# A change to a kernel

A Trainium2 kernel in Tile. Each change is traced through the code before it is run; then its result is given, and at the end why.

## The inputs

From the reference program:

~~~python
D_MODEL = 1024
BATCH = 1
SEQ = 512
DEPTH = 1
MEM_LEN = 256
ATTN_HEADS = 16
ATTN_KV_HEADS = 4
HEAD_DIM = 64
WINDOW = 128
BLOCK = 128
SSD_EXPAND = 2
D_INNER = SSD_EXPAND * D_MODEL
SSD_HEAD_DIM = 64
SSD_HEADS = D_INNER // SSD_HEAD_DIM
SSD_GROUPS = 8
D_STATE = 128
CONV_K = 5
CHUNK = 128
X_HEADS = 4
X_HEAD_DIM = 128
D_FF = 4 * D_MODEL
EPS = 1e-6
Q_W = ATTN_HEADS * HEAD_DIM
KV_W = ATTN_KV_HEADS * HEAD_DIM
BC_W = SSD_GROUPS * D_STATE
XBC_W = D_INNER + 2 * BC_W
DT_W = 2 * SSD_HEADS
GATE_W = 2 * D_MODEL
OFF_K = Q_W
OFF_V = OFF_K + KV_W
OFF_Z = OFF_V + KV_W
OFF_XBC = OFF_Z + D_INNER
OFF_DT = OFF_XBC + XBC_W
OFF_GATE = OFF_DT + DT_W
D_IN_PROJ = OFF_GATE + GATE_W
CHUNK_2 = 64
ROPE_THETA = 10000.0
A_HEADS = 8
A_DK = 64
A_DV = 64
CONV_K_2 = 4
B_HEADS = 8
B_KV_HEADS = 2
B_HD = 64
IDX_HEADS = 8
IDX_HD = 64
TOPK_MAX = 256
N_GROUPS = 4
EXPERTS_PER_GROUP = 4
N_EXPERTS = N_GROUPS * EXPERTS_PER_GROUP
TOPK_IN_GROUP = 2
D_EXPERT = 256
A_QK_W = A_HEADS * A_DK
def setup_inputs(seed=0):
    out = dict(first_inputs(seed))
    for name, value in second_inputs(seed + 1).items():
        if name != "x":
            out[name + "_2"] = value
    return out
def setup_inputs(seed=0):
    import zlib
    import numpy as np
    out = dict(_drawn_inputs(seed))
    spreads = {}
    factors = {'attn_sink': 7.432,
     'conv_b': 2.708,
     'd_skip': 3.666,
     'norm_cross': 5.583,
     'norm_mem': 5.48,
     'b_gate_2': 5.098,
     'a_norm_g_2': 3.445,
     'b_router_group_2': 27.217,
     'b_router_expert_2': 12.046,
     'final_norm_g_2': 8.0,
     'norm_ffn': 3.907,
     'norm2_g_2': 3.138}
    for name, (base, spread) in spreads.items():
        noise = np.random.default_rng([zlib.crc32(name.encode()), seed]).standard_normal(out[name].shape)
        drawn = base * np.exp(spread * noise) if base else spread * noise
        out[name] = jnp.asarray(drawn.astype(out[name].dtype))
    for name, factor in factors.items():
        out[name] = (out[name] * factor).astype(out[name].dtype)
    return out
~~~

## The kernel

This version passes the check below. Parts that the changes do not touch are left out, as marked.

~~~python
import math
from contextlib import ExitStack
import numpy as np
import concourse.bass as bass
import concourse.tile as tile
from concourse import mybir
F32 = mybir.dt.float32
F32R = mybir.dt.float32r
BF16 = mybir.dt.bfloat16
I32 = mybir.dt.int32
AF = mybir.ActivationFunctionType
OP = mybir.AluOpType
AX = mybir.AxisListType
PSUM = bass.MemoryType.PSUM
DRAM = bass.MemoryType.DRAM
EPS = 1e-6
NEG = -1.0e30
OFF_K, OFF_V, OFF_Z, OFF_XBC = 1024, 1280, 1536, 3584
OFF_DT, OFF_GATE = 7680, 7744
def _units_b(w, cols):
    K = w.shape[0]
    kt = K // 128
    return np.ascontiguousarray(
        np.stack([w[:, c].reshape(kt, 128, 128).transpose(1, 0, 2) for c in cols]))
def _blk(c0, n=128):
    return slice(c0, c0 + n)
def host_arrays(inp):
# ... lines 28 to 32 left out
    def units_a(w, C=256, kt=4):
        K, N = w.shape
        return np.ascontiguousarray(
            w.reshape(K // (128 * kt), kt, 128, N // C, C).transpose(3, 0, 2, 1, 4))
    def units_bt(w, kt=8):
        K, N = w.shape
        return np.ascontiguousarray(
            w.reshape(K // (128 * kt), kt, 128, N // 128, 128).transpose(3, 0, 2, 1, 4))
# ... lines 41 to 102 left out
    same = (i[:, None] // 64) == (i[None, :] // 64)
# ... lines 104 to 119 left out
    c3[:, 384:448] = np.tile(128 * np.arange(16), 4)[None, :]
# ... lines 121 to 142 left out
class Emit:
    def __init__(self, tc, a, out, dbg=None, stop=None):
        self.tc, self.a, self.out = tc, a, out
        self.nc = tc.nc
        self.dbg = dbg or {}
        self.stop = stop
        self.wn = 0
        self.wpool = 0
    def run(self):
        with ExitStack() as ctx:
            P = lambda n, b: self.pool(ctx, n, b)
# ... lines 154 to 159 left out
            self.dp = ctx.enter_context(self.tc.tile_pool(name="d", bufs=1, space=DRAM))
# ... lines 161 to 168 left out
    def pool(self, stack, n, b):
        return stack.enter_context(self.tc.tile_pool(name=n, bufs=b, reuse_waits="tile"))
    def psum(self, stack, n, mm, sa, sm):
        self.mm, self.sa, self.sm = (stack.enter_context(self.tc.tile_pool(name=f"{t}{n}", bufs=b, space=PSUM, reuse_waits="tile"))
                                     for t, b in (("mm", mm), ("sa", sa), ("sm", sm)))
# ... lines 174 to 203 left out
    def ck(self, name):
        if self.stop == name:
            raise Stop()
    def dump(self, name, ap_out_fn):
        if name in self.dbg:
            ap_out_fn(self.dbg[name])
    def G(self, name, shape=(128, 512), dt=F32):
        return self.g2.tile(list(shape), dt, tag="g", name=name)
    def A(self, name, shape=(128, 4, 512), dt=F32R):
        return self.ap8.tile(list(shape), dt, tag="a8", name=name)
    def S(self, name, w, dt=F32, p=128):
        return self.sp.tile([p, w], dt, tag="s", name=name)
    def PM(self, name="mm"):
        return self.mm.tile([128, 512], F32, tag="mm", name=name)
    def I(self, name, shape=(128, 512), dt=F32):
        return self.gi.tile(list(shape), dt, tag="gi", name=name)
    def PA(self, name="sa"):
        return self.sa.tile([128, 512], F32, tag="sa", name=name)
    def PS(self, name="sm"):
        return self.sm.tile([128, 512], F32, tag="sm", name=name)
    def load_w(self, src, kt, C):
# ... lines 225 to 227 left out
        raw = self.wraw.tile([128, kt, C], F32, tag="raw", name="wr")
        nc.sync.dma_start(raw, src)
        w.hi = self.whi.tile([128, kt, C], F32R, tag="hi", name="wh")
        w.lo = self.wlo.tile([128, kt, C], F32R, tag="lo", name="wl")
# ... lines 232 to 234 left out
        e.tensor_tensor(w.lo, raw, w.hi.bitcast(F32), op=OP.subtract)
        return w
    def mm3(self, out, lh, ll, rh, rl, start, stop, skip=False):
        mm = self.nc.tensor.matmul
        mm(out, lh, rh, start=start, stop=False, skip_group_check=skip)
        mm(out, lh, rl, start=False, stop=False, skip_group_check=skip)
        mm(out, ll, rh, start=False, stop=stop, skip_group_check=skip)
    def proj_b(self, ps, units, act, halves=False):
# ... lines 243 to 260 left out
    def proj_a(self, banks, units, act):
        n = sum(u.kt for u in units)
        k = 0
        for u in units:
            for t in range(2 * len(banks)):
                d = banks[t // 2][:, (t % 2) * 256:(t % 2 + 1) * 256]
                for j in range(u.kt):
                    ah, al = act(k + j, t)
                    self.mm3(d, ah, al, u.hi[:, j, :], u.lo[:, j, :],
                             k + j == 0 and t % 2 == 0, k + j == n - 1 and t % 2 == 1, True)
            k += u.kt
    def split(self, hi, lo, src, scale=None):
        nc = self.nc
        if scale is None:
            nc.scalar.copy(hi, src)
            nc.vector.tensor_sub(lo, src, hi.bitcast(F32))
        else:
            nc.scalar.activation(hi, src, AF.Copy, scale=scale)
            nc.vector.scalar_tensor_tensor(lo, src, scale, hi.bitcast(F32), op0=OP.mult, op1=OP.subtract)
    def bcast_row(self, dst, src, n):
        self.nc.sync.dma_start(dst, bass.AP(tensor=src.tensor, offset=src.offset, ap=[[0, 128], [1, n]]))
    def rstd(self, out, ss, n, eps=EPS):
        nc = self.nc
        w = out.shape[-1]
        nc.gpsimd.tensor_scalar(ss, ss, 1.0 / n, eps, op0=OP.mult, op1=OP.add)
        nc.gpsimd.tensor_tensor(out, ss, self.mhalf[:out.shape[0], :1].to_broadcast([out.shape[0], w]), op=OP.pow)
    def rsqrt(self, v, eps, scale=1.0, tile=None):
        nc = self.nc
        w = v.shape[-1]
        tile = tile or self.S
        x, y, t = tile("nx", w), tile("ny", w), tile("nt", w)
        nc.vector.tensor_scalar(x, v, scale, eps, op0=OP.mult, op1=OP.add)
# ... lines 293 to 301 left out
        gB = [self.G("gB") for _ in range(2)]
        for i in range(2):
            self.bcast_row(gB[i], self.a[gname][512 * i:512 * i + 512], 512)
        hi = [self.A("hTh", (128, 4, 512)) for _ in range(2)]
        lo = [self.A("hTl", (128, 4, 512)) for _ in range(2)]
        def step(t, x):
            ss, r = self.S("ss", 1), self.S("r", 1)
            nc.scalar.activation(self.G("sq", (128, 1024), BF16), x, AF.Square, accum_out=ss)
            self.rstd(r, ss, 1024)
            for h in range(2):
                xn = self.G("xn")
                nc.vector.scalar_tensor_tensor(xn, x[:, 512 * h:512 * h + 512], r, gB[h], op0=OP.mult, op1=OP.mult)
                ps = self.PS("tr")
                for j in range(4):
                    nc.tensor.transpose(ps[:, j * 128:(j + 1) * 128], xn[:, j * 128:(j + 1) * 128], self.ident)
                pv = ps.rearrange("p (k t) -> p k t", k=4)
                self.split(hi[h][:, :, t * 128:(t + 1) * 128], lo[h][:, :, t * 128:(t + 1) * 128], pv)
        return (step, lambda k: (hi[k // 4][:, k % 4, :], lo[k // 4][:, k % 4, :]),
                lambda k, t: (hi[k // 4][:, k % 4, t * 128:(t + 1) * 128], lo[k // 4][:, k % 4, t * 128:(t + 1) * 128]))
    def consts(self):
        nc, a = self.nc, self.a
        c = self.c0.tile([128, 768], F32, name="consts")
        nc.sync.dma_start(c, a["consts"])
        self.ident, self.MU, self.ML = c[:, 0:128], c[:, 128:256], c[:, 256:384]
        self.Elast, self.Efirst = c[:, 384:512], c[:, 512:640]
        self.mhalf = self.c0.tile([128, 1], F32, name="mhalf")
        nc.vector.memset(self.mhalf, -0.5)
    def consts1(self):
        nc, a = self.nc, self.a
        v = self.cp.tile([128, 160 + 32 + 16 + 16 + 32 + 2], F32, name="vecs")
# ... lines 332 to 344 left out
    def load_x(self, name="x"):
        t = [self.A("x", (128, 2, 1024), F32) for _ in range(2)]
        for i in range(4):
            self.nc.sync.dma_start(t[i // 2][:, i % 2, :], self.a[name][i * 128:(i + 1) * 128, :])
        return [t[i // 2][:, i % 2, :] for i in range(4)]
# ... lines 350 to 352 left out
        xs = self.load_x()
# ... lines 354 to 365 left out
        xs = self.w_out("w_out", self.mB, 0.5)
# ... lines 367 to 375 left out
    def wb(self, i):
        return self.load_w(self.a["win_b"][i], 8, 128)
    def attn_in(self):
# ... lines 379 to 391 left out
        self.v = [self.cp.tile([128, 2, 256], F32, name=f"v{i}") for i in range(2)]
        ps = [self.PM() for _ in range(2)]
# ... lines 394 to 397 left out
    def attention(self):
# ... lines 399 to 407 left out
        for i in range(8):
# ... lines 409 to 413 left out
            for hf in range(2):
# ... lines 415 to 425 left out
                for b in range(4):
                    k0, k1 = max(0, b - 1) * 128, min(4, b + 2) * 128
                    L = k1 - k0
# ... lines 429 to 475 left out
    def dt_section(self):
        nc, a = self.nc, self.a
        ps = self.PM()
        self.proj_b(ps, [self.wb(10)], self.hB)
        R = slice(0, 64)
# ... lines 481 to 484 left out
        nc.scalar.activation(x, ps[R], AF.Identity, bias=self.dtb_col)
# ... lines 486 to 499 left out
        self.csd = self.dp.tile([64, 512], F32, name="csd")
# ... lines 501 to 507 left out
        T = self.cp.tile([128, 5, 256], F32, name="dtT")
# ... lines 509 to 521 left out
        self.ncs = self.cp.tile([128, 4, 32], F32, name="ncs")
# ... lines 523 to 525 left out
    def gates1(self, f0, f1):
        nc = self.nc
        if f0 == 0:
            self.gt1 = self.dp.tile([16, 128, 512], F32, name="gt1")
        for f in range(f0, f1):
            pg = self.PM()
            self.proj_b(pg, [self.wb(43 + f)], self.hB)
            ta = self.I("ta")
            nc.scalar.activation(ta, pg, AF.Tanh, scale=0.5)
            nc.sync.dma_start(self.gt1[f], ta)
    def branch_a(self):
        nc, a = self.nc, self.a
        atB = lambda k: (self.atH[k // 4][:, k % 4, :], self.atL[k // 4][:, k % 4, :])
        self.ma = self.dp.tile([8, 128, 512], F32, name="ma")
        for f in range(8):
            ta = self.I("ta")
            nc.sync.dma_start(ta, self.gt1[f])
            pa = self.PM()
            self.proj_b(pa, [self.load_w(a["w_ab"][f, 0], 8, 128)], atB)
            nc.vector.scalar_tensor_tensor(ta, ta, 1.0, pa, op0=OP.add, op1=OP.mult)
            nc.sync.dma_start(self.ma[f], ta)
    def conv(self, ps, ct, ntap, first, silu_scale=True):
        nc = self.nc
        o = self.I("cv")
        nc.scalar.activation(o, ps, AF.Identity, bias=self.cb(ct), scale=self.cw(ct, 2))
# ... lines 551 to 569 left out
        ps = [self.PM() for _ in range(2)]
# ... lines 571 to 579 left out
    def ssd_p1(self, g, inp):
        nc, a = self.nc, self.a
        (BT, CT, X0, X1), zs = inp
        H = slice(4 * g, 4 * g + 4)
# ... lines 584 to 593 left out
        ps = self.PA("bt")
# ... lines 595 to 598 left out
        ps = self.PA("cb")
        for c in range(4):
            nc.tensor.matmul(ps[:, ts[c]], BT[:, ts[c]], CT[:, ts[c]], start=True, stop=True)
        CB = self.G("CB", (128, 4, 128))
        nc.scalar.copy(CB, ps.rearrange("p (c l) -> p c l", c=4))
        D = []
# ... lines 605 to 613 left out
        ys = [self.G("y") for _ in range(2)]
# ... lines 615 to 652 left out
    def ssd_p2(self, g, st, yh, yl, j0):
        nc = self.nc
        CT, zs, pv, ys = st
        H = slice(4 * g, 4 * g + 4)
# ... lines 657 to 756 left out
    def add_units(self, xs, src, nk, act, scale=1.0, last=True, then=None):
# ... lines 758 to 768 left out
        U = [[self.load_w(src[i, h], 4, 256) for h in range(nk)] for i in range(n, 4)]
        step = then() if then else None
        w = 1024 - 256 * n
        for t in range(4):
# ... lines 773 to 782 left out
            if step:
                step(t, xs[t])
    def w_out(self, name, act, scale):
        xs = self.load_x()
        self.add_units(xs, self.a[name], 2, act, scale, then=self.then("norm_cross"))
        self.dump_x("x1", xs)
        return xs
    def then(self, gname):
        def go():
            step, self.nB, _ = self.norm_T(gname)
            return step
        return go
    def cross_mem(self):
        nc, a = self.nc, self.a
        gB = [self.G("gB") for _ in range(2)]
# ... lines 798 to 803 left out
        hT = [[self.G("mT", (128, 2, 256), F32R) for _ in range(2)] for _ in range(4)]
# ... lines 805 to 820 left out
    def cross_keys(self):
        a, hT = self.a, self.mT
        mB = lambda k: tuple(z[:, k % 2, :] for z in hT[k // 2])
        self.mA = lambda k, t: tuple(z[:, k % 2, t * 128:(t + 1) * 128] for z in hT[k // 2])
        self.xk = [[self.G("xk", (128, 2, 256), F32R) for _ in range(2)] for _ in range(2)]
        for f in range(4):
            ps = self.PA()
            self.proj_b(ps[:, :256], [self.load_w(a["w_xk"][f, 0], 8, 128)], mB)
            hi, lo = (z[:, f % 2, :] for z in self.xk[f // 2])
            self.split(hi, lo, ps[:, :256])
    def cross_values(self):
        a = self.a
        self.xv = [[self.G("xv", (128, 2, 256), F32R) for _ in range(2)] for _ in range(2)]
        for n in range(2):
            ps = self.PA()
            self.proj_a([ps], [self.load_w(a["w_xv"][n, h], 4, 256) for h in range(2)], self.mA)
            self.split(self.xv[n][0], self.xv[n][1], ps.rearrange("p (t c) -> p t c", t=2))
    def cross(self, xs):
        nc, a = self.nc, self.a
        hB = self.nB
        oh = self.A("oh")
        ol = self.A("ol")
        sc = float(np.float32(128.0 ** -0.5))
        def scores(h):
# ... lines 845 to 852 left out
            P = [self.G("P", (128, 2, 256)) for _ in range(2)]
# ... lines 854 to 882 left out
        P = scores(0)
        for h in range(4):
            nxt = scores(h + 1) if h < 3 else None
            values(h, P)
            P = nxt
# ... lines 888 to 893 left out
        def up(c):
            uh, ul = self.A("uh"), self.A("ul")
            for j in range(4):
                ps = self.PM()
                self.proj_b(ps, [self.load_w(a["w_up"][4 * c + j, 0], 8, 128)], hB, c == 0 and j < 2)
                r = self.G("r")
                nc.scalar.activation(r, ps, AF.Relu)
                nc.vector.scalar_tensor_tensor(r, ps, 0.0, r, op0=OP.max, op1=OP.mult)
                nc.scalar.copy(uh[:, j, :], r)
                nc.gpsimd.tensor_tensor(ul[:, j, :], r, uh[:, j, :].bitcast(F32), op=OP.subtract)
            return uh, ul
# ... lines 905 to 913 left out
        gB = [self.G("gB") for _ in range(2)]
        for i in range(2):
            self.bcast_row(gB[i], self.a["norm_final"][512 * i:512 * i + 512], 512)
        def step(t, x):
            ss, r = self.S("ss", 1), self.S("r", 1)
            nc.scalar.activation(self.G("sq", (128, 1024), BF16), x, AF.Square, accum_out=ss)
            self.rstd(r, ss, 1024)
            for h in range(2):
                xh = x[:, 512 * h:512 * h + 512]
                nc.vector.scalar_tensor_tensor(xh, xh, r, gB[h], op0=OP.mult, op1=OP.mult)
        return step
    def final_norm(self, xs, gname, out):
        nc = self.nc
        gB = self.A("gB", (128, 1024), F32)
        self.bcast_row(gB, self.a[gname], 1024)
        for t in range(4):
            ss, r = self.S("ss", 1), self.S("r", 1)
            nc.scalar.activation(self.I("sq", (128, 1024), BF16), xs[t], AF.Square, accum_out=ss)
            self.rstd(r, ss, 1024)
            nc.vector.scalar_tensor_tensor(xs[t], xs[t], r, gB, op0=OP.mult, op1=OP.mult)
            nc.sync.dma_start(out[t * 128:(t + 1) * 128, :], xs[t])
    def dump_x(self, name, xs):
        if name in self.dbg:
            for t in range(4):
                self.nc.sync.dma_start(self.dbg[name][t * 128:(t + 1) * 128, :], xs[t])
    def softplus(self, x, e, u, l):
        nc = self.nc
        nc.scalar.activation(e, x, AF.Abs)
        nc.scalar.activation(e, e, AF.Exp, scale=-1.0)
        nc.vector.tensor_scalar(u, e, 1.0, None, op0=OP.add)
        nc.scalar.activation(l, u, AF.Ln)
        nc.vector.scalar_tensor_tensor(e, u, -1.0, e, op0=OP.add, op1=OP.subtract)
        nc.vector.reciprocal(u, u)
        nc.vector.tensor_mul(e, e, u)
        nc.vector.tensor_sub(l, l, e)
        nc.vector.scalar_tensor_tensor(x, x, 0.0, l, op0=OP.max, op1=OP.add)
    def block2(self, xs):
        nc, a = self.nc, self.a
        xd = self.dp.tile([512, 1024], F32, name="xd")
# ... lines 953 to 988 left out
    def consts2(self):
        nc, a = self.nc, self.a
        c = self.cp.tile([128, 544], F32, name="consts2")
# ... lines 992 to 996 left out
        v = self.cp.tile([128, 16 + 48 + 64 + 2], F32, name="vecs2")
# ... lines 998 to 1006 left out
        pos = self.cp.tile([128, 4], I32, name="pos")
# ... lines 1008 to 1013 left out
        T = self.cp.tile([128, 2, 4, 32], F32, name="rope")
# ... lines 1015 to 1033 left out
    def w2b(self, i):
        return self.load_w(self.a["w2_b"][i, 0], 8, 128)
    def proj2a(self, n):
        ps = [self.PM() for _ in range(2)]
        self.proj_a(ps, [self.load_w(self.a["w2_a"][n, h], 4, 256) for h in range(2)], self.hA)
        return ps
    def misc(self):
        nc, a = self.nc, self.a
        ps = self.PM()
        self.proj_b(ps, [self.w2b(0)], self.hB, True)
        raw = self.G("raw")
# ... lines 1045 to 1057 left out
        be = raw[0:8]
        nc.scalar.activation(be, be, AF.Tanh, scale=0.5)
        nc.vector.tensor_scalar(be, be, 0.5, 0.5, op0=OP.mult, op1=OP.add)
        self.gd = self.dp.tile([3, 8, 512], F32, name="gd")
# ... lines 1062 to 1064 left out
        ps = self.PS("mt")
# ... lines 1066 to 1068 left out
        T = self.cp.tile([128, 5, 4, 8], F32, name="cols2")
# ... lines 1070 to 1075 left out
        gl = self.cp.tile([128, 4, 4, 2], F32, name="gl")
# ... lines 1077 to 1085 left out
        for s in range(2):
            R = slice(64 * s, 64 * s + 64)
# ... lines 1088 to 1091 left out
    def rope(self, dst, src, t, nh):
        nc = self.nc
        A = self.G("rA", (128, nh, 2, 32))
        B = self.G("rB", (128, nh, 2, 32))
        f = lambda ap: ap.rearrange("p h s d -> p (h s) d")
        bc = lambda ap: ap[:, t, None, :].to_broadcast([128, 2 * nh, 32])
        nc.vector.tensor_tensor(f(A), f(src), bc(self.cos), op=OP.mult)
        nc.vector.tensor_tensor(f(B), f(src), bc(self.sin), op=OP.mult)
        for d in dst(0):
            nc.gpsimd.tensor_tensor(d, A[:, :, 0, :], B[:, :, 1, :], op=OP.subtract)
        for d in dst(1):
            nc.gpsimd.tensor_tensor(d, A[:, :, 1, :], B[:, :, 0, :], op=OP.add)
# ... lines 1104 to 1107 left out
        ps = self.PA("ik")
# ... lines 1109 to 1120 left out
        ps = [self.PA("kt") for _ in range(2)]
# ... lines 1122 to 1151 left out
    def index(self):
        nc = self.nc
        REPL = -2.0e38
        self.bias = []
        for t in range(4):
            L = 128 * (t + 1)
# ... lines 1158 to 1165 left out
            for h in range(8):
                R = slice(64 * (h % 2), 64 * (h % 2) + 64)
# ... lines 1168 to 1184 left out
    def dsa(self, t):
# ... lines 1186 to 1188 left out
        L = 128 * (t + 1)
# ... lines 1190 to 1195 left out
        for h in range(8):
            R = slice(64 * (h % 2), 64 * (h % 2) + 64)
# ... lines 1198 to 1221 left out
    def dump_T(self, name, hi, lo):
        nc = self.nc
        for i in range(4):
            d = self.G("dbg")
            nc.vector.tensor_add(d, hi[:, i, :].bitcast(F32), lo[:, i, :].bitcast(F32))
            nc.sync.dma_start(self.dbg[name][i * 128:(i + 1) * 128, :], d)
    def tok_T(self, o, hi, lo, t, P):
        nc = self.nc
        pt = P("ot")
        for i in range(4):
            nc.tensor.transpose(pt[:, i * 128:(i + 1) * 128], o[:, i * 128:(i + 1) * 128], self.ident)
        ts = slice(t * 128, t * 128 + 128)
        self.split(hi[:, :, ts], lo[:, :, ts], pt.rearrange("p (i t) -> p i t", i=4))
    def B(self, name, shape=(128, 2, 8, 128), dt=F32):
        return self.b8.tile(list(shape), dt, tag="b8", name=name)
# ... lines 1237 to 1293 left out
    def gdn_a(self):
        nc, a, T4 = self.nc, self.a, self.T4
        self.ab = self.dp.tile([4, 4, 8, 32, 32], F32, name="ab")
        at = [self.B("AT") for _ in range(2)]
# ... lines 1298 to 1302 left out
        for t in range(4):
            for hg in range(2):
                hs = slice(4 * hg, 4 * hg + 4)
                E = self.I("E", (128, 4, 128))
# ... lines 1307 to 1317 left out
                for i in range(2):
                    for s in range(2):
                        R = slice(64 * s, 64 * s + 64)
# ... lines 1321 to 1328 left out
            for b in range(4):
                B = slice(32 * b, 32 * b + 32)
# ... lines 1331 to 1338 left out
    def gdn_solve(self):
        nc = self.nc
        S = self.B("S", (128, 2, 1024))
        A, U = S[:, 0], S[:, 1]
# ... lines 1343 to 1345 left out
        P = self.I("prod")
# ... lines 1347 to 1352 left out
        ub = self.dp.tile([4, 4, 8, 32, 32], F32, name="ub")
# ... lines 1354 to 1356 left out
        for t in range(4):
            nc.gpsimd.memset(self.U[t], 0.0)
            for b in range(4):
                B = slice(32 * b, 32 * b + 32)
                nc.sync.dma_start(self.U[t][B, :, B], ub[t, b].rearrange("h j i -> j h i"))
    def gdn_apply(self):
        nc, T4 = self.nc, self.T4
        for t in range(4):
            for hg in range(2):
# ... lines 1366 to 1369 left out
                Y = self.I("Y")
# ... lines 1371 to 1374 left out
                Z = self.I("Z")
# ... lines 1376 to 1381 left out
                W = self.I("W", (128, 256))
# ... lines 1383 to 1402 left out
    def gates2(self):
        nc = self.nc
        self.gt = self.dp.tile([16, 128, 512], F32, name="gt")
        for f in range(16):
            pg = self.PM()
            self.proj_b(pg, [self.w2b(13 + f)], self.hB)
            ta = self.cp.tile([128, 512], F32, tag="ta", name="ta", bufs=2)
            nc.scalar.activation(ta, pg, AF.Tanh, bias=self.bg(f), scale=0.5)
            nc.sync.dma_start(self.gt[f], ta)
    def gdn_start(self):
        nc = self.nc
        self.oah, self.oal = self.B("oah", (128, 4, 512), F32R), self.B("oal", (128, 4, 512), F32R)
        self.Sb = []
        for i in range(3):
            x = self.I("S", (128, 4, 128))
            nc.gpsimd.memset(x, 0.0)
            self.Sb.append(x)
    def gdn(self, t):
# ... lines 1421 to 1434 left out
        for par in range(2):
            n = 2 * t + par
            R = slice(64 * par, 64 * par + 64)
            S = Sb[n % 3]
# ... lines 1439 to 1465 left out
        for par in range(2):
            R = slice(64 * par, 64 * par + 64)
# ... lines 1468 to 1500 left out
    def moe(self, act):
        with ExitStack() as c3:
            self.psum(c3, 4, 3, 3, 2)
            self.mr = self.pool(c3, "mr", 8)
            self.gi = self.pool(c3, "mt", 5)
            self.cp = self.pool(c3, "c3", 1)
            if act is None:
                xs = self.load_x("x4_in")
                step = self.route_begin()
                for t in range(4):
                    step(t, xs[t])
            else:
                xs = self.load_x("xd")
                self.add_units(xs, self.a["w_out2"], 2, act, 0.5, then=self.route_begin)
# ... lines 1515 to 1521 left out
    def route_begin(self):
        nc, a = self.nc, self.a
        c = self.cp.tile([128, 472], F32, name="consts3")
        nc.sync.dma_start(c, a["consts3"])
        self.c3 = c
        tri = self.tri = self.cp.tile([128, 2, 128], BF16, name="tri")
        nc.vector.tensor_copy(tri, c[:, 0:256].rearrange("p (a b) -> p a b", a=2))
        wr = self.cp.tile([128, 8, 20], F32, name="wrt")
        nc.sync.dma_start(wr, a["w_rt"])
        gr = self.cp.tile([128, 8], F32, name="grt")
        nc.sync.dma_start(gr, a["norm2_g_2"].rearrange("(k p) -> p k", p=128))
        nc.vector.tensor_tensor(wr, wr, gr[:, :, None].to_broadcast([128, 8, 20]), op=OP.mult)
        br = self.cp.tile([128, 20], F32, name="brt")
        self.bcast_row(br, a["b_rt"], 20)
        gB = self.A("gB", (128, 1024), F32)
        self.bcast_row(gB, a["norm2_g_2"], 1024)
        self.hmd = self.dp.tile([512, 1024], F32, name="hmd")
        xns = self.A("xn", (128, 2, 1024), F32)
        hTs = self.A("hT", (128, 2, 8, 128), F32)
        klt = c[:, 456:472].rearrange("p (j k) -> p j k", j=4)
        self.lg = self.cp.tile([128, 4, 5, 4], F32, name="lg")
        self.O = self.cp.tile([128, 2, 4, 4, 4], F32, name="O")
        self.sel = self.cp.tile([128, 4, 16], BF16, name="sel")
        self.tk = self.cp.tile([128, 2, 4, 2, 16], BF16, name="tk")
        s = self.cp.tile([128, 2, 200], F32, name="rnk")
        def step(t, x):
            xn, hT = xns[:, t % 2, :], hTs[:, t % 2]
            ss = self.S("ss", 1)
            r = self.S("r", 1)
            for h in range(2):
                pt = self.PS("tr")
                for j in range(4):
                    nc.tensor.transpose(pt[:, j * 128:(j + 1) * 128], x[:, (4 * h + j) * 128:(4 * h + j + 1) * 128],
                                        self.ident)
                (nc.scalar.copy if h else nc.vector.tensor_copy)(hT[:, 4 * h:4 * h + 4, :],
                                                                 pt.rearrange("p (k t) -> p k t", k=4))
            nc.scalar.activation(xn, x, AF.Square, accum_out=ss)
            self.rstd(r, ss, 1024)
            ps = self.PA("rt")
            for k in range(8):
                nc.tensor.matmul(ps[:, 0:20], hT[:, k, :], wr[:, k, :], start=(k == 0), stop=(k == 7))
            v = self.lg[:, t]
            nc.vector.scalar_tensor_tensor(v.rearrange("p g j -> p (g j)"), ps[:, 0:20], r, br, op0=OP.mult, op1=OP.add)
            u = s[:, t % 2]
            eq, gt = (u[:, i:i + 80].rearrange("p (g j k) -> p g j k", g=5, j=4) for i in (0, 80))
            rk, oh = u[:, 160:180].rearrange("p (g j) -> p g j", g=5), u[:, 180:184]
            vj = v[:, :, :, None].to_broadcast([128, 5, 4, 4])
            vk = v[:, :, None, :].to_broadcast([128, 5, 4, 4])
            nc.vector.tensor_tensor(eq, vk, vj, op=OP.is_equal)
            nc.vector.tensor_tensor(gt, vk, vj, op=OP.is_gt)
            nc.vector.tensor_tensor(eq, eq, klt[:, None].to_broadcast([128, 5, 4, 4]), op=OP.mult)
            nc.vector.tensor_tensor(gt, gt, eq, op=OP.add)
            nc.vector.tensor_reduce(rk, gt, AX.X, OP.add)
            nc.vector.tensor_scalar(oh, rk[:, 4], 0.0, None, op0=OP.is_equal)
            for i in range(2):
                nc.vector.scalar_tensor_tensor(self.O[:, i, t], rk[:, 0:4], float(i), oh[:, :, None].to_broadcast([128, 4, 4]),
                                               op0=OP.is_equal, op1=OP.mult)
            e16 = lambda i: self.O[:, i, t].rearrange("p g j -> p (g j)")
            nc.vector.tensor_tensor(self.sel[:, t], e16(0), e16(1), op=OP.add)
            for i in range(2):
                nc.gpsimd.tensor_tensor(self.tk[:, i, t], e16(i)[:, None].to_broadcast([128, 2, 16]),
                                        c[:, 448 + 2 * t:450 + 2 * t, None].to_broadcast([128, 2, 16]), op=OP.mult)
            nc.vector.scalar_tensor_tensor(xn, x, r, gB, op0=OP.mult, op1=OP.mult)
            nc.sync.dma_start(self.hmd[t * 128:(t + 1) * 128, :], xn)
        return step
    def route_end(self):
        nc, a, c, O = self.nc, self.a, self.c3, self.O.rearrange("p r t g j -> p r t (g j)")
        self.iota = c[:, 256:384]
        e128 = c[:, 384:448].rearrange("p (t e) -> p t e", t=4)
        s = self.cp.tile([128, 900], F32, name="rsc")
        pos = [0]
        def tmp(*shape):
            n = int(np.prod(shape))
            ap = s[:, pos[0]:pos[0] + n]
            pos[0] += n
            if len(shape) == 1:
                return ap
            if len(shape) == 2:
                return ap.rearrange("p (a b) -> p a b", a=shape[0])
            return ap.rearrange("p (a b c) -> p a b c", a=shape[0], b=shape[1])
# ... lines 1602 to 1604 left out
        for d in range(1, 4):
            nc.tensor.matmul(pp[:, 16 * d:64], self.tri[:, 1], sel[:, 0:64 - 16 * d], start=False, stop=(d == 3),
                             skip_group_check=True)
        pl = tmp(2, 4)
        w2 = tmp(2, 4, 16)
        nc.vector.tensor_tensor(w2, O, pp[:, None, 0:64].to_broadcast([128, 2, 64]).rearrange("p r (t e) -> p r t e", t=4),
                                op=OP.mult)
        nc.vector.tensor_reduce(pl, w2, AX.X, OP.add)
        self.pl = [pl[:, i] for i in range(2)]
        self.idx = self.cp.tile([128, 16], I32, name="idx")
        self.slots(0, self.idx, self.PA("ix"), [self.I("oh", (128, 4, 128), BF16) for _ in range(2)])
        self.start_gather()
        pc = self.PA("ct")
        for t in range(4):
            nc.tensor.matmul(pc[:, 0:16], self.tri[:, 1], self.sel[:, t], start=(t == 0), stop=(t == 3))
        self.count = self.cp.tile([128, 16], I32, name="count")
        nc.vector.tensor_copy(self.count, pc[:, 0:16])
        self.most = self.cp.tile([128, 1], I32, name="most")
# ... lines 1623 to 1625 left out
        lv = self.lg.rearrange("p t g j -> p (t g) j")
        m20, p, tot = tmp(20), tmp(4, 5, 4), tmp(4, 5)
        pv = p.rearrange("p t g j -> p (t g) j")
        nc.vector.tensor_reduce(m20, lv, AX.X, OP.max)
        nc.vector.tensor_tensor(pv, lv, m20[:, :, None].to_broadcast([128, 20, 4]), op=OP.subtract)
        nc.scalar.activation(pv, pv, AF.Exp)
        nc.vector.tensor_reduce(tot.rearrange("p t g -> p (t g)"), pv, AX.X, OP.add)
        nc.vector.reciprocal(tot, tot)
        nc.vector.tensor_tensor(p, p, tot[:, :, :, None].to_broadcast([128, 4, 5, 4]), op=OP.mult)
        cw, base, row = tmp(2, 4), tmp(2, 4), tmp(2, 4)
        w5 = w2.rearrange("p r t (g j) -> p r t g j", g=4)
        for i in range(2):
            nc.vector.tensor_tensor(w5[:, i], self.O[:, i], p[:, :, 0:4], op=OP.mult)
        nc.vector.tensor_reduce(cw, w2, AX.X, OP.add)
        for i in range(2):
            nc.vector.tensor_tensor(w2[:, i], O[:, i], e128, op=OP.mult)
        nc.vector.tensor_reduce(base, w2, AX.X, OP.add)
        nc.vector.scalar_tensor_tensor(row, pl, 127.0, base, op0=OP.min, op1=OP.add)
        tp = tmp(4)
        nc.vector.tensor_tensor(tp, cw[:, 0], cw[:, 1], op=OP.add)
        nc.vector.reciprocal(tp, tp)
        gp = tmp(4)
        nc.vector.tensor_reduce(gp, p[:, :, 4], AX.X, OP.max)
        nc.vector.scalar_tensor_tensor(tp, tp, 0.5, gp, op0=OP.mult, op1=OP.mult)
        nc.vector.tensor_tensor(cw, cw, tp[:, None].to_broadcast([128, 2, 4]), op=OP.mult)
        f, m = tmp(2, 4), tmp(2, 4)
        nc.vector.tensor_scalar(f, pl, 128.0, None, op0=OP.is_lt)
        nc.vector.tensor_tensor(f, f, cw, op=OP.mult)
        nc.vector.tensor_tensor(m, cw, f, op=OP.subtract)
        self.more = [(base[:, i], m[:, i]) for i in range(2)]
        cm, q = tmp(2, 4), tmp(2, 4)
        nc.vector.tensor_scalar(q, base, 1920.0, None, op0=OP.is_lt)
        nc.vector.tensor_tensor(cm, f, q, op=OP.mult)
        nc.vector.tensor_tensor(f, f, cm, op=OP.subtract)
        self.cw = [cm[:, i] for i in range(2)]
        self.cwl = tmp(4)
        nc.vector.tensor_tensor(self.cwl, f[:, 0], f[:, 1], op=OP.add)
        self.rows = self.cp.tile([128, 2, 4], I32, name="rows")
        nc.vector.tensor_scalar(self.rows, row, 1919.0, None, op0=OP.min)
        pz = tmp(4)
        nc.vector.tensor_scalar(q, q, -1.0, 1.0, op0=OP.mult, op1=OP.add)
        nc.vector.scalar_tensor_tensor(q, pl, 1.0, q, op0=OP.add, op1=OP.mult)
        nc.vector.tensor_tensor(pz, q[:, 0], q[:, 1], op=OP.add)
        nc.vector.tensor_scalar(pz, pz, 1.0, None, op0=OP.subtract)
        z = self.I("zo", (128, 4, 128))
        nc.vector.tensor_tensor(z, self.iota[:, None].to_broadcast([128, 4, 128]), pz[:, :, None].to_broadcast([128, 4, 128]),
                                op=OP.is_equal)
        pz = self.PA("zt")
        for t in range(4):
            nc.tensor.transpose(pz[:, t * 128:(t + 1) * 128], z[:, t, :], self.ident)
        self.oh15 = self.cp.tile([128, 4, 128], F32R, name="oh15")
        nc.scalar.copy(self.oh15, pz.rearrange("p (t c) -> p t c", t=4))
    def slots(self, j, idx, ps, ohs):
        nc = self.nc
        for r in range(2):
            oh = ohs[r]
            for t in range(4):
                p = self.pl[r][:, t:t + 1]
                if j:
                    nc.vector.tensor_scalar(oh[:, t, :], self.iota, 128.0 * j, p, op0=OP.add, op1=OP.is_equal)
                else:
                    nc.vector.tensor_scalar(oh[:, t, :], self.iota, p, None, op0=OP.is_equal)
                for h in range(2):
                    nc.tensor.matmul(ps[:, 0:16], oh[:, t, :], self.tk[:, r, t, h], start=(r + t + h == 0),
                                     stop=(r == 1 and t == 3 and h == 1))
        nc.vector.tensor_scalar(idx, ps[:, 0:16], 1000.0, None, op0=OP.add)
    def load_m(self, raw):
        nc = self.nc
        w = W()
        shape = list(raw.shape)
        self.wn += 1
        if self.wn % 3 == 0:
            w.hi, w.lo = (self.M[:, i].rearrange("p (a b) -> p a b", a=shape[1]) if len(shape) == 3 else self.M[:, i]
                          for i in range(2))
        else:
            w.hi = self.whi.tile(shape, F32R, tag="hi", name="mh")
            w.lo = self.wlo.tile(shape, F32R, tag="lo", name="ml")
        nc.scalar.copy(w.hi, raw)
        e = nc.gpsimd if self.wn % 4 < self.wpool else nc.vector
        e.tensor_tensor(w.lo, raw, w.hi.bitcast(F32), op=OP.subtract)
        return w
    def gather(self, dst, col):
        self.nc.gpsimd.indirect_dma_start(out=dst, out_offset=None, in_=self.hmd,
                                          in_offset=bass.IndirectOffsetOnAxis(ap=col, axis=0),
                                          bounds_check=511, oob_is_err=False)
    def slots_T(self, G, t):
        nc = self.nc
        for h in range(2):
            pt = self.PS("tr")
            for j in range(4):
                nc.tensor.transpose(pt[:, j * 128:(j + 1) * 128], G[:, (4 * h + j) * 128:(4 * h + j + 1) * 128], self.ident)
            self.split(t[:, 0, 4 * h:4 * h + 4], t[:, 1, 4 * h:4 * h + 4], pt.rearrange("p (k t) -> p k t", k=4))
        return t
    def load_gu(self, e):
        r = []
        for u in range(2):
            if (2 * e + u) % 11 < 8:
                raw = self.mr.tile([128, 4, 512], F32, tag="mr", name="mr")
            else:
                raw = self.A("mr", (128, 4, 512), F32)
            self.nc.sync.dma_start(raw, self.a["w_egu"][e, u])
            r.append(raw)
        return r
    def gate_up(self, t, raws):
        ps = self.PM("gu")
        for u in range(4):
            w = self.load_m(raws[u // 2][:, 2 * (u % 2):2 * (u % 2) + 2])
            for j in range(2):
                k = 2 * u + j
                self.mm3(ps, t[:, 0, k], t[:, 1, k], w.hi[:, j, :], w.lo[:, j, :], k == 0, k == 7)
        th = self.I("th", (128, 256))
        self.swiglu(th, ps)
        return th
    def swiglu(self, th, ps):
        nc = self.nc
        nc.scalar.activation(th, ps[:, 0:256], AF.Tanh, scale=0.5)
        nc.vector.scalar_tensor_tensor(th, th, 1.0, ps[:, 0:256], op0=OP.add, op1=OP.mult)
        nc.vector.tensor_tensor(th, th, ps[:, 256:512], op=OP.mult)
    def load_d(self, e):
        r = []
        for k in range(2):
            raw = self.wraw.tile([128, 1024], F32, tag="raw", name="wr")
            self.nc.sync.dma_start(raw, self.a["w_ed"][e, k])
            r.append(raw)
        return r
    def down(self, th, W):
        nc = self.nc
        pt = self.PA("at")
        for j in range(2):
            nc.tensor.transpose(pt[:, j * 128:(j + 1) * 128], th[:, j * 128:(j + 1) * 128], self.ident)
        at = self.I("at", (128, 2, 2, 128), F32R)
        self.split(at[:, 0], at[:, 1], pt[:, 0:256].rearrange("p (k t) -> p k t", k=2))
        py = [self.PA("y") for _ in range(2)]
        for k in range(2):
            w = W[k]
            for n in range(2):
                ns = slice(512 * n, 512 * n + 512)
                self.mm3(py[n], at[:, 0, k], at[:, 1, k], w.hi[:, ns], w.lo[:, ns], k == 0, k == 1)
        return py
    def store(self, py, e):
        nc = self.nc
        y = self.Y[:, e % 2]
        nc.scalar.copy(y[:, 0:512], py[0])
        nc.vector.tensor_copy(y[:, 512:1024], py[1])
        nc.sync.dma_start(self.yd[128 * e:128 * e + 128, :], y)
    def start_gather(self):
        nc = self.nc
        g = self.A("G", (128, 2, 1024), F32)
        nc.gpsimd.memset(g, 0.0)
        self.G = [g[:, 0, :], g[:, 1, :]]
        for e in range(2):
            self.gather(self.G[e], self.idx[:, e:e + 1])
        self.gT = [self.A("gT", (128, 2, 8, 128)) for _ in range(2)]
        self.M = self.A("M", (128, 2, 1024))
        self.Y = self.A("Y", (128, 2, 1024), F32)
    def experts(self, xs):
        self.yd = self.dp.tile([15 * 128, 1024], F32, name="yd")
        G, gT = self.G, self.gT
        self.slots_T(G[0], gT[0])
        prev = None
        raws = self.load_gu(0)
        for e in range(16):
            th = self.gate_up(gT[e % 2], raws)
            rd = self.load_d(e)
            if e < 15:
                raws = self.load_gu(e + 1)
                self.slots_T(G[(e + 1) % 2], gT[(e + 1) % 2])
            if e < 14:
                self.gather(G[e % 2], self.idx[:, e + 2:e + 3])
            if e == 14:
                self.overflow(xs)
            if prev is not None:
                th_, rd_ = prev
                self.store(self.down(th_, [self.load_m(r) for r in rd_]), e - 1)
            prev = th, rd
        w = [self.load_m(r) for r in rd]
        for s in range(2):
            self.combine(xs, s)
        self.scatter(xs, self.down(th, w))
    def scatter(self, xs, py):
        nc = self.nc
        y = self.M
        for n in range(2):
            ns = slice(512 * n, 512 * n + 512)
            self.split(y[:, 0, ns], y[:, 1, ns], py[n])
        for t in range(4):
            for n in range(2):
                ns = slice(512 * n, 512 * n + 512)
                ps = self.PM("sc")
                for i in range(2):
                    nc.tensor.matmul(ps, self.oh15[:, t], y[:, i, ns], start=(i == 0), stop=(i == 1))
                nc.vector.scalar_tensor_tensor(xs[t][:, ns], ps, self.cwl[:, t:t + 1], xs[t][:, ns], op0=OP.mult, op1=OP.add)
    def overflow(self, xs):
        nc, a, tc = self.nc, self.a, self.tc
        yo = self.dp.tile([3 * 16 * 128, 1024], F32, name="yo")
        ixd = self.dp.tile([3, 16, 128, 1], I32, name="ixd")
        T = [self.A(n, (128, 2, 1024), d) for n, d in (("ov0", F32), ("ov1", F32R), ("ov2", F32R))]
        raw, g, hi, lo = T[0][:, 0], T[0][:, 1], T[1][:, 0], T[1][:, 1]
        gT = T[2].rearrange("p s (k t) -> p s k t", k=8)
        th = self.I("th", (128, 256))
        at = self.I("at", (128, 2, 2, 128), F32R)
        oh = self.I("oh", (128, 4, 128), BF16)
        v = self.S("ovi", 21, I32)
        cnd = self.dp.tile([16, 1], I32, name="cnd")
        nc.sync.dma_start(cnd.rearrange("e o -> o e"), self.count[0:1, :])
        f = self.S("ovf", 8)
        ps, pt, py = self.PM("ovg"), self.PS("ovt"), [self.PA("ovy") for _ in range(2)]
        most = nc.values_load(self.most[0:1, 0:1], min_val=0, max_val=512)
        def unit(src):
            nc.sync.dma_start(raw, src)
            nc.scalar.copy(hi, raw)
            nc.vector.tensor_tensor(lo, raw, hi.bitcast(F32), op=OP.subtract)
        with tc.If(most > 128):
            for j in range(3):
                self.slots(j + 1, v[:, 0:16], pt, [oh, oh])
                nc.sync.dma_start(ixd[j].rearrange("e p o -> p (e o)"), v[:, 0:16])
            nc.vector.memset(g, 0.0)
# ... lines 1843 to 1885 left out
    def combine(self, xs, s):
        nc = self.nc
        for t in range(4):
            if t % 2 == 0:
                g = self.A("yg", (128, 2, 1024), F32)
            nc.gpsimd.indirect_dma_start(out=g[:, t % 2, :], out_offset=None, in_=self.yd,
                                         in_offset=bass.IndirectOffsetOnAxis(ap=self.rows[:, s, t:t + 1], axis=0))
            nc.vector.scalar_tensor_tensor(xs[t], g[:, t % 2, :], self.cw[s][:, t:t + 1], xs[t], op0=OP.mult, op1=OP.add)
def emit(tc, aps, out, dbg=None, stop=None):
    Emit(tc, aps, out, dbg, stop).run()
def kernel(**inputs):
# ... lines 1897 to 1900 left out
    for name, arr in host_arrays(inputs).items():
# ... lines 1902 to 1904 left out
        aps[name] = nc.dram_tensor(key, arr.shape, mybir.dt.from_np(arr.dtype), kind="ExternalInput").ap()
    out = nc.dram_tensor("out_0_dram", (512, 1024), F32, kind="ExternalOutput").ap()
# ... lines 1907 to 1911 left out
~~~

## The check

Each version is built for the chip and then run in the instruction-level simulator with its race detector on. The run must end, and the outputs must be finite and agree with the reference within bounds. A version can fail by a data race, a semaphore race, a deadlock, NaN or inf, wrong values, a read of memory that it has not written, or a refusal by the build. The simulator fills memory that was never written with NaN and refuses most reads of bytes that still belong to an earlier tile. Tile gives a tile its slot at its first write; tiles of one tag take their slots in the order in which the code first writes them, while other ready work may be reordered; a deadlock over slots is found when the kernel is built. The race detector takes semaphore waits and drains, with what follows from them, as order. Queue order serves between TensorE's matmuls and transposes, except in the row-tile case below; on another engine it does not order a compute instruction's write after an earlier compute instruction's read, whatever the distance. It also counts as data races, when nothing orders them, two engines on one PSUM bank and 32-partition quadrant, reads included; two matmuls from different row tiles of one tiling mode into one bank and quadrant; and two Pool instructions in which different Q7 cores both read or both write the same 16 partitions, the cores being counted from each operand's start partition. A wait on an engine's compute instruction covers its earlier compute instructions. Most reads of SBUF or PSUM bytes last written under another tensor's name are refused, padding included.

## Change 1, to the kernel above

~~~diff
--- before.py
+++ after.py
@@ -1536,8 +1536,8 @@
         gB = self.A("gB", (128, 1024), F32)
         self.bcast_row(gB, a["norm2_g_2"], 1024)
         self.hmd = self.dp.tile([512, 1024], F32, name="hmd")
-        xns = self.A("xn", (128, 2, 1024), F32)
-        hTs = self.A("hT", (128, 2, 8, 128), F32)
+        self.G = self.A("G", (128, 2, 1024), F32)
+        self.Y = self.A("Y", (128, 2, 1024), F32)
         klt = c[:, 456:472].rearrange("p (j k) -> p j k", j=4)
         self.lg = self.cp.tile([128, 4, 5, 4], F32, name="lg")
         self.O = self.cp.tile([128, 2, 4, 4, 4], F32, name="O")
@@ -1545,7 +1545,7 @@
         self.tk = self.cp.tile([128, 2, 4, 2, 16], BF16, name="tk")
         s = self.cp.tile([128, 2, 200], F32, name="rnk")
         def step(t, x):
-            xn, hT = xns[:, t % 2, :], hTs[:, t % 2]
+            xn, hT = self.G[:, t % 2], self.Y[:, t % 2].rearrange("p (k t) -> p k t", k=8)
             ss = self.S("ss", 1)
             r = self.S("r", 1)
             for h in range(2):
@@ -1581,7 +1581,8 @@
             for i in range(2):
                 nc.gpsimd.tensor_tensor(self.tk[:, i, t], e16(i)[:, None].to_broadcast([128, 2, 16]),
                                         c[:, 448 + 2 * t:450 + 2 * t, None].to_broadcast([128, 2, 16]), op=OP.mult)
-            nc.vector.scalar_tensor_tensor(xn, x, r, gB, op0=OP.mult, op1=OP.mult)
+            nc.scalar.activation(xn, x, AF.Copy, scale=r)
+            nc.gpsimd.tensor_tensor(xn, xn, gB, op=OP.mult)
             nc.sync.dma_start(self.hmd[t * 128:(t + 1) * 128, :], xn)
         return step
     def route_end(self):
@@ -1654,27 +1655,40 @@
         nc.vector.tensor_tensor(m, cw, f, op=OP.subtract)
         self.more = [(base[:, i], m[:, i]) for i in range(2)]
         cm, q = tmp(2, 4), tmp(2, 4)
-        nc.vector.tensor_scalar(q, base, 1920.0, None, op0=OP.is_lt)
+        nc.vector.tensor_scalar(q, base, 1792.0, None, op0=OP.is_lt)
         nc.vector.tensor_tensor(cm, f, q, op=OP.mult)
-        nc.vector.tensor_tensor(f, f, cm, op=OP.subtract)
         self.cw = [cm[:, i] for i in range(2)]
-        self.cwl = tmp(4)
-        nc.vector.tensor_tensor(self.cwl, f[:, 0], f[:, 1], op=OP.add)
         self.rows = self.cp.tile([128, 2, 4], I32, name="rows")
-        nc.vector.tensor_scalar(self.rows, row, 1919.0, None, op0=OP.min)
-        pz = tmp(4)
-        nc.vector.tensor_scalar(q, q, -1.0, 1.0, op0=OP.mult, op1=OP.add)
-        nc.vector.scalar_tensor_tensor(q, pl, 1.0, q, op0=OP.add, op1=OP.mult)
-        nc.vector.tensor_tensor(pz, q[:, 0], q[:, 1], op=OP.add)
-        nc.vector.tensor_scalar(pz, pz, 1.0, None, op0=OP.subtract)
-        z = self.I("zo", (128, 4, 128))
-        nc.vector.tensor_tensor(z, self.iota[:, None].to_broadcast([128, 4, 128]), pz[:, :, None].to_broadcast([128, 4, 128]),
-                                op=OP.is_equal)
-        pz = self.PA("zt")
-        for t in range(4):
-            nc.tensor.transpose(pz[:, t * 128:(t + 1) * 128], z[:, t, :], self.ident)
-        self.oh15 = self.cp.tile([128, 4, 128], F32R, name="oh15")
-        nc.scalar.copy(self.oh15, pz.rearrange("p (t c) -> p t c", t=4))
+        nc.vector.tensor_scalar(self.rows, row, 1791.0, None, op0=OP.min)
+        self.late = []
+        for e in (14, 15):
+            o = O[:, :, :, e]
+            z, wt = tmp(4), tmp(4)
+            nc.vector.scalar_tensor_tensor(q, pl, 1.0, o, op0=OP.add, op1=OP.mult)
+            nc.vector.tensor_tensor(z, q[:, 0], q[:, 1], op=OP.add)
+            nc.vector.tensor_scalar(z, z, 1.0, None, op0=OP.subtract)
+            nc.vector.tensor_tensor(q, f, o, op=OP.mult)
+            nc.vector.tensor_tensor(wt, q[:, 0], q[:, 1], op=OP.add)
+            self.late.append((z, wt))
+    def late_slots(self):
+        nc = self.nc
+        self.ohl, self.wl = [], []
+        for z, wt in self.late:
+            oh = self.I("zo", (128, 4, 128))
+            for t in range(4):
+                nc.gpsimd.tensor_scalar(oh[:, t, :], self.iota, z[:, t:t + 1], None, op0=OP.is_equal)
+            pz = self.PS("zt")
+            for t in range(4):
+                nc.tensor.transpose(pz[:, t * 128:(t + 1) * 128], oh[:, t, :], self.ident)
+            r = self.cp.tile([128, 4, 128], F32R, name=f"ohl{len(self.wl)}")
+            nc.scalar.copy(r, pz.rearrange("p (t c) -> p t c", t=4))
+            pw = self.PS("zw")
+            for t in range(4):
+                nc.tensor.matmul(pw[:, 0:1], oh[:, t, :], wt[:, t:t + 1], start=(t == 0), stop=(t == 3))
+            w = self.cp.tile([128, 1], F32, name=f"wl{len(self.wl)}")
+            nc.vector.tensor_copy(w, pw[:, 0:1])
+            self.ohl.append(r)
+            self.wl.append(w)
     def slots(self, j, idx, ps, ohs):
         nc = self.nc
         for r in range(2):
@@ -1719,7 +1733,7 @@
     def load_gu(self, e):
         r = []
         for u in range(2):
-            if (2 * e + u) % 11 < 8:
+            if (2 * e + u) % 11 not in (5, 6, 7):
                 raw = self.mr.tile([128, 4, 512], F32, tag="mr", name="mr")
             else:
                 raw = self.A("mr", (128, 4, 512), F32)
@@ -1770,16 +1784,13 @@
         nc.sync.dma_start(self.yd[128 * e:128 * e + 128, :], y)
     def start_gather(self):
         nc = self.nc
-        g = self.A("G", (128, 2, 1024), F32)
-        nc.gpsimd.memset(g, 0.0)
-        self.G = [g[:, 0, :], g[:, 1, :]]
+        self.G = [self.G[:, e] for e in range(2)]
         for e in range(2):
             self.gather(self.G[e], self.idx[:, e:e + 1])
         self.gT = [self.A("gT", (128, 2, 8, 128)) for _ in range(2)]
         self.M = self.A("M", (128, 2, 1024))
-        self.Y = self.A("Y", (128, 2, 1024), F32)
     def experts(self, xs):
-        self.yd = self.dp.tile([15 * 128, 1024], F32, name="yd")
+        self.yd = self.dp.tile([14 * 128, 1024], F32, name="yd")
         G, gT = self.G, self.gT
         self.slots_T(G[0], gT[0])
         prev = None
@@ -1792,29 +1803,40 @@
                 self.slots_T(G[(e + 1) % 2], gT[(e + 1) % 2])
             if e < 14:
                 self.gather(G[e % 2], self.idx[:, e + 2:e + 3])
+            if e == 3:
+                self.late_slots()
             if e == 14:
                 self.overflow(xs)
             if prev is not None:
                 th_, rd_ = prev
-                self.store(self.down(th_, [self.load_m(r) for r in rd_]), e - 1)
+                py = self.down(th_, [self.load_m(r) for r in rd_])
+                if e < 15:
+                    self.store(py, e - 1)
+                else:
+                    y = [self.late_y(0, py)]
             prev = th, rd
         w = [self.load_m(r) for r in rd]
         for s in range(2):
             self.combine(xs, s)
-        self.scatter(xs, self.down(th, w))
-    def scatter(self, xs, py):
-        nc = self.nc
-        y = self.M
+        y.append(self.late_y(1, self.down(th, w)))
+        self.scatter(xs, y)
+    def late_y(self, i, py):
+        nc = self.nc
+        y = self.gT[i].rearrange("p s k t -> p s (k t)")
         for n in range(2):
             ns = slice(512 * n, 512 * n + 512)
-            self.split(y[:, 0, ns], y[:, 1, ns], py[n])
+            self.split(y[:, 0, ns], y[:, 1, ns], py[n], self.wl[i])
+        return y
+    def scatter(self, xs, ys):
+        nc = self.nc
         for t in range(4):
             for n in range(2):
                 ns = slice(512 * n, 512 * n + 512)
                 ps = self.PM("sc")
-                for i in range(2):
-                    nc.tensor.matmul(ps, self.oh15[:, t], y[:, i, ns], start=(i == 0), stop=(i == 1))
-                nc.vector.scalar_tensor_tensor(xs[t][:, ns], ps, self.cwl[:, t:t + 1], xs[t][:, ns], op0=OP.mult, op1=OP.add)
+                for e, y in enumerate(ys):
+                    for i in range(2):
+                        nc.tensor.matmul(ps, self.ohl[e][:, t], y[:, i, ns], start=(e + i == 0), stop=(e + i == 2))
+                nc.vector.tensor_tensor(xs[t][:, ns], xs[t][:, ns], ps, op=OP.add)
     def overflow(self, xs):
         nc, a, tc = self.nc, self.a, self.tc
         yo = self.dp.tile([3 * 16 * 128, 1024], F32, name="yo")
~~~

### Trace

**Step 1. The diff in order.**
- `route_begin`: tiles `xn`, `hT` (tag a8) become `self.G`, `self.Y`, same sizes.
- `step`: `xn` is half `t % 2` of `self.G`, `hT` the same half of `self.Y`. The final normalised row moves from one Vector op to a ScalarE Copy with scale `r` plus a Pool multiply by `gB`.
- `route_end`: the bound goes from 1920 to 1792 and the clamp from 1919 to 1791; expert 15's one-hot is replaced by `z, wt` pairs for experts 14 and 15.
- `late_slots` (new): tag gi, tag sm (PSUM), four cp tiles.
- `load_gu`: residues 5, 6, 7 use a8 instead of 8, 9, 10.
- `start_gather`: no new G, no memset, no new Y.
- `experts`: `yd` has 14 blocks; `late_slots` at e = 3; expert 14 also goes to `late_y`.
- `late_y`, `scatter`: results go to `gT[i]`, and four matmuls run per bank.

**Step 2. The name `self.G`.** `G` is also a method, and `self.G = self.A("G", ...)` now shadows it from `route_begin` on. Is it called later? `step` calls only `self.S`, `self.PS`, `self.PA` and `self.rstd`; `route_end` uses `self.PA`, `self.I`, `self.cp`; the printed expert code makes no such call. Before, `start_gather` shadowed it too, so the new window runs only from `route_begin` to `start_gather`. Part of `add_units` in that window is left out; nothing printed there calls `self.G(`. In `start_gather`, the comprehension reads the tile fully before the name is rebound, and all four steps have been traced by then.

**Step 3. Step shapes and order.** `self.G[:, t % 2]` is [128, 1024]; `self.Y[:, t % 2].rearrange(..., k=8)` is [128, 8, 128], as the two half-copies need. For t = 0: Y half 0 is copied from PSUM, G half 0 gets the Square, then Copy × `r`, then Pool × `gB`, then the DMA to `hmd`. At t = 2 the Square rewrites half 0 after the t = 0 DMA reads it; both name one tile, so Tile emits the wait. The arithmetic remains (x·r)·g. The Trainium skill's ScalarE page allows a per-partition [128,1] scale operand, and Pool touches only SBUF here. All Pool operands start at partition 0, so each core keeps its own 16 partitions.

**Step 4. Removed memset.** Indices at or above 512 skip rows: `bounds_check=511, oob_is_err=False`, and an empty slot holds 1000. Do skipped rows hold unwritten data? G half 0 was wholly written by t = 2 and half 1 by t = 3, under the same tile name. Thus an empty slot holds a finite normalised row. The gather's write follows the DMA read of that half as a tracked dependence, and its `hmd` read depends on the four DMA writes. An empty slot's output is never selected with nonzero weight. This closes.

**Step 5. Slots of a8.** Before, the lasting tiles in the expert phase were two of xs, G, two gT, M and Y: seven. They are still seven; G and Y just start earlier, in place of `xn` and `hT`. The first writes go `gB`, Y, G, then gT[0], M at the first `load_m`, gT[1]. Indices 5, 6, 7 are loaded for e = 2 (u = 1) and e = 3; later 16–18 and 27–29. At e = 14, indices 30 and 31 have residues 8 and 9, so they use the eight-slot mr pool; formerly they took a8 just before the three `ov` tiles. Indices 28 and 29 are consumed by `gate_up(14)`, ahead of `overflow`. Pressure at that point falls.

**Step 6. `route_end` arithmetic.** Visible temporaries were 328 floats including `cwl` and `pz`; now they total 320 + 16 = 336 out of 900. The few hidden lines cannot be counted, but the growth is 8. `O[:, :, :, e]` is [128, 2, 4], matching `pl`, `f`, `q`. `q` is consumed by `cm` before the loop overwrites it. For expert 14 with pl = 5: (5 + 1)·1 − 1 = 5; unselected gives −1, which matches no iota. A token may have both 14 and 15, and each gets its own `z`. `f` is no longer reduced by `cm`, so `wt` is the full kept weight; pl ≥ 128 has f = 0 and no one-hot match. For base 1792 or 1920, `cm` is 0 and the row clamps to 1791. `self.more` uses `m`, computed before any of this.

**Step 7. `late_slots`.** `oh[:, t, :]` compares iota with a [128,1] fp32 scalar on Pool, both in SBUF. The Trainium skill does not say which compare ops Pool refuses; printed code already uses Pool `tensor_scalar`. The transpose yields [slot, token]; `r` is F32R [128, 4, 128]. `pw[:, 0:1]` accumulates over four t with start at 0 and stop at 3, contracting tokens, so `w[slot]` is the weight or 0. The transposes and the weight sum have separate `PS` tiles, hence separate banks while both are live. Names `ohl0`, `wl0`, `ohl1`, `wl1` differ, as `v{i}` does in `attn_in`, so a one-buffer pool keeps all four.

Could tag gi jam? Around e = 3 the order is th2, at1, th3, zo0, zo1, at2. With five slots, th2 and th3 are live while both zo tiles pass, and at1 depends only on earlier work; at2 finds the fifth slot or one freed by zo0. No tile waits on a later one. The cp growth is about 2 KiB, with no total available.

**Step 8. The last trips.** Stores at e = 1 to 14 write experts 0 to 13: exactly 14 · 128 = 1792 rows of `yd`, all before `combine`. At e = 15, `gate_up` reads gT[1]; then `late_y(0, ...)` writes gT[0], last read by `gate_up(14)`. After the loop `late_y(1, ...)` writes gT[1], last read by `gate_up(15)`. Does `slots_T` still write either? Its last call, at e = 14, is for gT[1], before `gate_up(15)`. `overflow` makes its own local `gT` from `T[2]`; part of it is left out.

**Step 9. Scaled split and scatter.** `self.split(..., py[n], self.wl[i])` gives hi = round(py·w) and lo = py·w − hi, with one PSUM input on Vector. Empty slots become finite × 0 = 0. In `scatter` e + i runs 0, 1, 1, 2: one start and one stop, four full-array matmuls in one bank. PSUM's first flag clears once, as the skill's PSUM page requires of a group. The add reads xs from SBUF and `ps` from PSUM, which is legal. The weight is already inside y, so dropping `cwl` loses nothing.

**Step 10. Weighing.** No fault follows from the printed lines. The riskiest new access is the gather into G without a memset; it closes because `nc.scalar.activation(xn, x, AF.Copy, scale=r)` and the Pool multiply wrote both halves in full under the same tile. The residual risk is the hidden part of `add_units`, the cp total and the Pool compare. The forecast is that the version passes.

Verdict before the run: it passes the check (chance of passing: 86 in 100).

### Result

The version passed the check.

## Why change 1 passed

A near version deadlocked:

~~~text
DeadlockException: Deadlock detected!
Tile ov0_19323 (needed by I-19351, BassTileConditionalBlock from kernel.py::1860) is waiting for a slot of tag 'a8' of pool 'a8' (bufs=10); only 8 of that tag's slots are held (by M_17826, Y_17507, gT_17824, gT_17825, mr_19303, mr_19305, x_17132, x_17133), but this control-flow block can't start until as many are free as its body uses.
Tile mh_19789 (needed by I-19791, InstTensorCopy from kernel.py::1717) is waiting for a slot of tag 'hi' of pool 'whi' (bufs=2); all of that tag's slots are held by mh_19749, mh_19779.
[cut]
~~~

From that version to this one:

~~~diff
--- before.py
+++ after.py
@@ -1734,5 +1734,5 @@
         r = []
         for u in range(2):
-            if (2 * e + u) % 11 < 8:
+            if (2 * e + u) % 11 not in (5, 6, 7):
                 raw = self.mr.tile([128, 4, 512], F32, tag="mr", name="mr")
             else:
~~~

The place that could most easily have broken is the a8 pool at `self.overflow(xs)` when e = 14. `late_y(0, py)` now writes gT[0] at e = 15, so its slot stays held across the conditional block. In the kernel before, gT[0] was last read by `gate_up` of expert 14, ahead of that block.

At e = 14, `load_gu(e + 1)` loads indices 30 and 31, residues 8 and 9. Under `(2 * e + u) % 11 < 8` both take a8 and are read only at e = 15. The near version thus holds x, x, gT, gT, M, Y, mr, mr: 8, as its message lists. The body needs ov0, ov1 and ov2: 11 slots against `bufs=10`. The message supplies the rule: the block cannot start until as many slots are free as its body still needs, here three, for ov0, ov1 and ov2.

With `not in (5, 6, 7)` the last two raws go to `mr`. Six are held, plus 3 makes 9. The earlier kernel had 7 + 3 = 10, which just fitted.

The message shows only part of the loop. Likely the mr tiles wait for their `load_m`, whose whi slots queue behind those of work placed after the block. The deadlock is found at build, so no program reaches a chip.

The trace in hindsight. Step 5 decided it: indices 30 and 31 leave a8 before the three `ov` tiles. It counted the lasting tiles as "still seven" without noting that gT[0] now outlives `overflow`, and it never set a total against the 10 slots. "Pressure at that point falls" holds on recount, 10 to 9, though only by one. Step 10 named the gather as riskiest rather than these slots.

"M at the first `load_m`" in step 5 depends on `wn`, which left-out lines advance. Steps 2, 6 and 8 also touch left-out lines.

The pass settles, for the simulator and builder, the doubts on the cp space, the Pool compare and the gi slots.

To carry over. When a change makes a tile live past a Tile conditional block, add the slots held across that block to those its body uses that are not already held, per tag, and compare with `bufs`; check which loads issued before the block are read only after it.
